# A change to a kernel

A Trainium2 kernel in Tile. Each change is traced through the code before it is run; then its result is given, and at the end why.

## The inputs

From the reference program:

~~~python
D_MODEL = 1024
BATCH = 1
SEQ = 1024
DEPTH = 1
SB_HEADS = 8
SB_HEAD_DIM = 128
SB_WIDTH = SB_HEADS * SB_HEAD_DIM
SB_BLOCK = 128
GDN_HEADS = 8
GDN_HEAD_DIM = 128
GDN_WIDTH = GDN_HEADS * GDN_HEAD_DIM
GDN_CONV = 4
GDN_CHUNK = 64
PEER_HEADS = 8
PEER_N_KEYS = 128
PEER_N_EXPERTS = PEER_N_KEYS * PEER_N_KEYS
PEER_D_KEY = 256
PEER_HALF = PEER_D_KEY // 2
PEER_TOPK = 16
PEER_TOKEN_BLOCK = 128
IN_WIDTH = 3 * SB_WIDTH + 3 * GDN_WIDTH + GDN_WIDTH + 2 * GDN_HEADS + 2 * D_MODEL
EPS = 1e-6
kernel_name = "hybrid_stickbreak_gdn_peer_block"
_drawn_inputs = setup_inputs
def setup_inputs(seed: int = 0) -> dict:
    key = jax.random.key(seed)
    ks = jax.random.split(key, 20)
    f32 = jnp.float32
    nrm = lambda k, shape, scale: jax.random.normal(k, shape, f32) * scale
    gain = lambda k, shape: 1.0 + 0.02 * jax.random.normal(k, shape, f32)
    dt = jnp.exp(jax.random.uniform(ks[7], (DEPTH, GDN_HEADS), f32, np.log(1e-3), np.log(1e-1)))
    return {
        "x": jax.random.normal(ks[0], (BATCH, SEQ, D_MODEL), f32),
        "mix_norm_w": gain(ks[1], (DEPTH, D_MODEL)),
        "w_in": nrm(ks[2], (DEPTH, D_MODEL, IN_WIDTH), D_MODEL ** -0.5),
        "sb_q_norm_w": gain(ks[3], (DEPTH, SB_HEAD_DIM)),
        "sb_k_norm_w": gain(ks[4], (DEPTH, SB_HEAD_DIM)),
        "gdn_conv_w": nrm(ks[5], (DEPTH, GDN_CONV, 3 * GDN_WIDTH), GDN_CONV ** -0.5),
        "gdn_a_log": jnp.log(jax.random.uniform(ks[6], (DEPTH, GDN_HEADS), f32, 1.0, 16.0)),
        "gdn_dt_bias": dt + jnp.log(-jnp.expm1(-dt)),
        "gdn_out_norm_w": gain(ks[8], (DEPTH, GDN_HEAD_DIM)),
        "w_branch_sb": nrm(ks[9], (DEPTH, SB_WIDTH, D_MODEL), SB_WIDTH ** -0.5),
        "w_branch_gdn": nrm(ks[10], (DEPTH, GDN_WIDTH, D_MODEL), GDN_WIDTH ** -0.5),
        "w_out": nrm(ks[11], (DEPTH, D_MODEL, D_MODEL), D_MODEL ** -0.5),
        "ffn_norm_w": gain(ks[12], (DEPTH, D_MODEL)),
        "peer_w_q": nrm(ks[13], (DEPTH, D_MODEL, PEER_HEADS * PEER_D_KEY), D_MODEL ** -0.5),
        "peer_keys1": nrm(ks[14], (DEPTH, PEER_HEADS, PEER_N_KEYS, PEER_HALF), PEER_HALF ** -0.5),
        "peer_keys2": nrm(ks[15], (DEPTH, PEER_HEADS, PEER_N_KEYS, PEER_HALF), PEER_HALF ** -0.5),
        "peer_u": nrm(ks[16], (DEPTH, PEER_N_EXPERTS, D_MODEL), D_MODEL ** -0.5),
        "peer_v": nrm(ks[17], (DEPTH, PEER_N_EXPERTS, D_MODEL), PEER_TOPK ** -0.5),
    }
def setup_inputs(seed=0):
    import zlib
    import numpy as np
    out = dict(_drawn_inputs(seed))
    spreads = {}
    factors = {'mix_norm_w': 2.896,
     'sb_q_norm_w': 7.777,
     'sb_k_norm_w': 7.49,
     'gdn_out_norm_w': 4.96,
     'ffn_norm_w': 24.874}
    for name, (base, spread) in spreads.items():
        noise = np.random.default_rng([zlib.crc32(name.encode()), seed]).standard_normal(out[name].shape)
        drawn = base * np.exp(spread * noise) if base else spread * noise
        out[name] = __import__('jax').numpy.asarray(drawn.astype(out[name].dtype))
    for name, factor in factors.items():
        out[name] = (out[name] * factor).astype(out[name].dtype)
    return out
~~~

## The kernel

This version passes the check below. Parts that the changes do not touch are left out, as marked.

~~~python
from contextlib import ExitStack, contextmanager
import numpy as np
import concourse.bass as bass
import concourse.tile as tile
from concourse import mybir
F32 = mybir.dt.float32
F32R = mybir.dt.float32r
BF16 = mybir.dt.bfloat16
I32 = mybir.dt.int32
U32 = mybir.dt.uint32
AF = mybir.ActivationFunctionType
OP = mybir.AluOpType
# ... lines 13 to 15 left out
P = 128
D = 1024
S = 1024
H = 8
TH = 512
NTB = TH // P
GT = 32
# ... lines 23 to 28 stand in the diff
C_BA = 7168
C_GS, C_GG = 7184, 8208
# ... lines 31 to 36 stand in the diff
        yield
        self.tc.cur_priority -= n
    def acts(self, ins):
        self.tc.stamp_issue_order_token(ins.ins, f"acttab{self.tok}")
    def back_to_exp(self):
        self.acts(self.nc.scalar.preload_act_table_set("natural_log_exp_and_others"))
        self.tok += 1
    def split(self, hi, lo, src, scale=None):
# ... lines 45 to 51 stand in the diff
    def mm3(self, out, l, r, first, last):
        mm = self.nc.tensor.matmul
        mm(out, l[0], r[0], start=first, stop=False)
        mm(out, l[0], r[1], start=False, stop=False)
        mm(out, l[1], r[0], start=False, stop=last)
    def rsqrt(self, out, x, pool, n):
# ... lines 58 to 60 left out
        nc.scalar.activation(a, a, AF.Exp, scale=-0.5)
# ... lines 62 to 64 left out
        nc.vector.tensor_scalar(b, b, -0.5, 1.5, op0=OP.mult, op1=OP.add)
        nc.vector.tensor_tensor(out, a, b, op=OP.mult)
    def load_w(self, src, c0, n=CB):
        hi = self.wp.tile([P, KD, n], F32R, name="w_hi")
        lo = self.wp.tile([P, KD, n], F32R, name="w_lo")
        for k0 in range(0, KD, 4):
            raw = self.wraw.tile([P, 4, n], F32, name="w_raw")
            self.nc.sync.dma_start(raw, src[k0 * P:(k0 + 4) * P, c0:c0 + n].rearrange("(k p) n -> p k n", p=P))
            for k in range(k0, k0 + 4, 2):
                self.split(hi[:, k:k + 2], lo[:, k:k + 2], raw[:, k - k0:k - k0 + 2])
        return hi, lo
# ... lines 76 to 84 left out
    def consts(self, cp, cg, cm, tp):
        nc, i = self.nc, self.i
        jp = tp.tile([P, P], I32, name="jp")
        nc.gpsimd.iota(jp, pattern=[[1, P]], base=0, channel_multiplier=-1)
        self.ident = cp.tile([P, P], F32, name="ident")
        nc.vector.tensor_scalar(self.ident, jp, 0.0, None, op0=OP.is_equal)
        self.identr = cm.tile([P, P], F32R, name="identr")
        nc.vector.tensor_scalar(self.identr, jp, 0.0, None, op0=OP.is_equal)
        self.strict = cm.tile([P, P], BF16, name="strict")
# ... lines 94 to 101 stand in the diff
        nc.vector.tensor_scalar(self.ntri, jp, 0.0, -1.0, op0=OP.is_le, op1=OP.mult)
        self.nones = cm.tile([P, P], F32R, name="nones")
        nc.vector.tensor_scalar(self.nones, jp, 1000.0, -1.0, op0=OP.is_le, op1=OP.mult)
        self.ones = cm.tile([P, P], F32, name="ones")
# ... lines 106 to 115 left out
        self.lev = []
        for l in range(7):
            m = cm.tile([P, P], BF16, name=f"lev{l}")
            nc.vector.tensor_single_scalar(jj, pp, l, op=OP.logical_shift_right)
            nc.vector.tensor_scalar(m, jj, 1.0, -1.0, op0=OP.is_equal, op1=OP.mult)
            nc.vector.tensor_tensor(m, m, self.strict, op=OP.mult)
            self.lev.append(m)
        def col(name, src, n):
            t = cm.tile([P, n], F32, name=name)
            nc.sync.dma_start(t, src)
            return t
        self.qw = col("qw", i["sb_q_norm_w"].rearrange("o p -> p o"), 1)
        nc.vector.tensor_scalar(self.qw, self.qw, float(P) ** -0.5, None, op0=OP.mult)
        self.kw = col("kw", i["sb_k_norm_w"].rearrange("o p -> p o"), 1)
        self.gow = col("gow", i["gdn_out_norm_w"].rearrange("o p -> p o"), 1)
        self.convw = cm.tile([P, 4, 24], F32, name="convw")
        for t in range(4):
            nc.sync.dma_start(self.convw[:, t], i["gdn_conv_w"][0, t].rearrange("(k p) -> p k", p=P))
        self.dtb = cm.tile([P, H], F32, name="dtb")
# ... lines 135 to 143 left out
        rows = tp.tile([P, 4], F32, name="rows")
# ... lines 145 to 192 left out
                ps2 = self.pmm.tile([P, 2, 2, P], F32, name="mm")
# ... lines 194 to 210 left out
            ps = self.pmm.tile([P, NTB, P], F32, name="mm")
# ... lines 212 to 218 left out
                ps2 = self.pmm.tile([P, 2, CB], F32, name="mm")
# ... lines 220 to 222 left out
    def sb_attend(self, half, head, q, kts, vs):
        nc, pool, mm = self.nc, self.ch, self.nc.tensor.matmul
        nb = len(kts)
        po = self.pc.tile([P, TH], F32, name="pc")
        pc = self.pc.tile([P, TH], F32, name="pc")
        for j in reversed(range(nb)):
            rel = j - (nb - NTB)
# ... lines 230 to 232 left out
            first, last = j == nb - 1, j == 0
# ... lines 234 to 237 left out
            nc.scalar.activation(t[:, c0:], t[:, c0:], AF.Exp, scale=-1.0)
            nc.scalar.activation(t[:, c0:], t[:, c0:], AF.Ln, bias=1.0)
            nc.vector.scalar_tensor_tensor(t[:, c0:], pz[:, c0:], 0.0, t[:, c0:], op0=OP.max, op1=OP.add)
            if diag:
                nc.vector.tensor_tensor(t[:, c0:d1], t[:, c0:d1], self.strict, op=OP.mult)
            hi = pool.tile([P, TH], F32R, name="sb_hi", bufs=3)
            lo = pool.tile([P, TH], F32R, name="sb_lo", bufs=3)
            self.split(hi[:, c0:], lo[:, c0:], t[:, c0:])
            mm(pz[:, c0:], self.ntri, hi[:, c0:], start=False, stop=True, skip_group_check=True)
            mm(pz[:, c0:], self.ntri, lo[:, c0:], start=False, stop=True, skip_group_check=True)
            if diag:
                mm(pz[:, c0:d1], self.identr, self.negr_strict, start=False, stop=True, skip_group_check=True)
            a = pool.tile([P, TH], F32, name="sb_a", bufs=3)
            if diag:
                nc.scalar.activation(a[:, c0:d1], pz[:, c0:d1], AF.Exp)
            if d1 < TH:
                nc.scalar.copy(a[:, d1:], pc[:, d1:])
                nc.vector.tensor_tensor(a[:, d1:], pz[:, d1:], a[:, d1:], op=OP.add)
                nc.scalar.activation(a[:, d1:], a[:, d1:], AF.Exp)
            mm(po[:, c0:], vs[j], a[:, c0:], start=first, stop=True, skip_group_check=True)
# ... lines 258 to 263 stand in the diff
    def sb_proj(self, half, hx, pair):
        nc = self.nc
        B = self.qkv.tile([P, 8, TH], F32, name="qkv")
# ... lines 267 to 291 left out
    def mixers(self, half, hx):
        tp = lambda name, bufs: self.tc.tile_pool(name=name, bufs=bufs, reuse_waits="tile")
        with self.tc.tile_pool(name="pj", bufs=2, side="right", reuse_waits="tile") as self.pj, tp("qkv", 2) as self.qkv, \
                tp("gg", 1) as gg:
            nxt = self.sb_proj(half, hx, 0)
            with tp("sc", 2) as self.ch:
                for pair in range(H // 2):
                    cur = nxt
                    with self.later(2000):
                        if pair < H // 2 - 1:
                            nxt = self.sb_proj(half, hx, pair + 1)
                        else:
                            G = self.gdn_gates(half, hx, gg)
# ... lines 305 to 316 left out
    def gdn_gates(self, half, hx, pool):
# ... lines 318 to 320 left out
        ps = self.pmm.tile([P, TH], F32, name="mm")[0:16]
# ... lines 322 to 325 left out
        ps = self.pmm.tile([P, NTB, 16], F32, name="mm")
# ... lines 327 to 336 left out
        nc.scalar.activation(e, e, AF.Exp, scale=-1.0)
        nc.scalar.activation(e, e, AF.Ln, bias=1.0)
        nc.vector.scalar_tensor_tensor(a, a, 0.0, e, op0=OP.max, op1=OP.add)
        nc.vector.tensor_tensor(g, a, self.nega[:, None, :].to_broadcast([P, NTB, H]), op=OP.mult)
        ps2 = self.pmm.tile([P, 2, n], F32, name="mm")
        nc.tensor.matmul(ps2[:, 0], self.tri_incl, f(g), start=True, stop=True)
        nc.tensor.matmul(ps2[:, 1], self.ones, f(g), start=True, stop=True)
        G = {"beta": beta}
        G["gc"], G["ngc"], G["wk"], G["eg"], G["egl"] = t("gc"), t("ngc"), t("wk"), t("eg"), t("egl")
        nc.vector.tensor_copy(f(G["gc"]), ps2[:, 0])
        nc.vector.tensor_scalar(f(G["ngc"]), ps2[:, 0], -1.0, None, op0=OP.mult)
# ... lines 348 to 354 left out
    def gdn_proj(self, half, hx, pair):
        nc, pool = self.nc, self.pj
        B = self.qkv.tile([P, 8, TH], F32, name="qkv")
        for n, col in enumerate((C_GQ, C_GK, C_GV, C_GZ)):
            w = self.load_w(self.i["w_in"][0], col + pair * CB)
            for h in range(2):
                ps = self.pmm.tile([P, TH], F32, name="mm")
# ... lines 362 to 365 left out
                else:
                    blk = n * H + pair * 2 + h
                    x = pool.tile([P, 2 * TH], F32, name="pj")[:, 0:3 + TH]
                    nc.vector.tensor_copy(x[:, 0:3], self.halo[:, blk])
                    nc.scalar.copy(x[:, 3:], ps)
                    nc.vector.tensor_copy(self.halo[:, blk], x[:, TH:TH + 3])
                    cw = lambda t: self.convw[:, t, blk:blk + 1]
                    nc.scalar.activation(y, ps, AF.Copy, scale=cw(3))
                    for t in range(3):
                        nc.vector.scalar_tensor_tensor(y, x[:, t:t + TH], cw(t), y, op0=OP.mult, op1=OP.add)
        self.acts(nc.scalar.activation(B, B, AF.Silu))
        self.back_to_exp()
        return [{nm: B[:, 2 * n + h] for n, nm in enumerate("qkvz")} for h in range(2)]
    def gdn_head(self, half, head, G, r):
        nc, pool, mm = self.nc, self.ch, self.nc.tensor.matmul
# ... lines 381 to 383 left out
        col = lambda nm, c: G[nm][:, c, head:head + 1]
        W = lambda nm, **kw: pool.tile([P, NTB, P], F32, name=nm, **kw)
# ... lines 386 to 388 left out
        for a, src in enumerate((qT, kT)):
            sq = W("g_TN").rearrange("p a b -> p (a b)")
            nc.scalar.activation(sq, src, AF.Square)
            for c in range(NTB):
                mm(pn2[:, a * 4 + c:a * 4 + c + 1], tb_sl(sq, c), self.ones[:, 0:1], start=True, stop=True)
        T = lambda nm: pool.tile([P, NTB], F32, name=nm)
        nrm = pool.tile([P, 8], F32, name="g_nrm")
        nc.vector.tensor_scalar(nrm, pn2, EPS, None, op0=OP.add)
        tq, tk = nrm[:, 0:4], nrm[:, 4:8]
        rk, rho, r2, br2, brr = T("g_rk"), T("g_rho"), T("g_r2"), T("g_br2"), None
        self.rsqrt(rk, tk, pool, NTB)
        nc.vector.tensor_tensor(rho, rk, tk, op=OP.mult)
        nc.vector.reciprocal(r2, tk)
        nc.vector.tensor_tensor(br2, r2, G["beta"][:, :, head], op=OP.mult)
# ... lines 403 to 412 stand in the diff
        MT = W("g_MT")
        for c in range(NTB):
            nc.vector.scalar_tensor_tensor(MT[:, c], pk[:, c], br2[:, c:c + 1], dec[:, c], op0=OP.mult, op1=OP.mult)
        M = W("g_M")
        p3 = pg()
# ... lines 418 to 429 stand in the diff
            lev = odd(self.lev[l])
            p4 = pg()
            for c in range(NTB):
                nc.tensor.transpose(p4[:, c], TT[:, c], self.ident)
            nc.scalar.copy(TN, p4)
            p5 = pg()[:, 0:2].rearrange("p c d -> p (c d)").rearrange("p (c d) -> p c d", c=NTB)
            for c in range(NTB):
                mm(p5[:, c], M[:, c], odd(TT[:, c]), start=True, stop=True)
            n = lev.shape[1]
            r4 = lambda a: a.rearrange("p c (b s) -> p c b s", s=1 << l)
            nc.vector.tensor_tensor(r4(X), r4(p5), lev[:, None].to_broadcast([P, NTB, n, 1 << l]), op=OP.mult)
            p6 = pg()[:, 0:2].rearrange("p c d -> p (c d)").rearrange("p (c d) -> p c d", c=NTB)
            for c in range(NTB):
# ... lines 443 to 448 stand in the diff
        at = W("g_at", bufs=1)
        nc.vector.tensor_tensor(at, pq, dec, op=OP.mult)
        kn, vn = W("g_kn", bufs=1), W("g_vn", bufs=1)
        p1 = pg()
        for c in range(NTB):
            nc.tensor.transpose(p1[:, c], tb_sl(kT, c), self.ident)
        for c in range(NTB):
            nc.scalar.activation(kn[:, c], p1[:, c], AF.Copy, scale=col("wk", c))
        p2 = pg()
        for c in range(NTB):
            nc.tensor.transpose(p2[:, c], tb_sl(vT, c), self.ident)
        for c in range(NTB):
            nc.scalar.activation(vn[:, c], p2[:, c], AF.Copy, scale=rho[:, c:c + 1])
        St = self.state[:, head]
        o = dec
        for c in range(NTB):
# ... lines 465 to 468 left out
            nc.vector.scalar_tensor_tensor(R, ps[:, 0], col("neg_eg", c), vn[:, c], op0=OP.mult, op1=OP.add)
            o1 = pool.tile([P, P], F32, name="g_o1")
            nc.scalar.activation(o1, ps[:, 1], AF.Copy, scale=col("eg", c))
            ps = self.pc.tile([P, P], F32, name="pc")
            mm(ps, TT[:, c], R, start=True, stop=True)
            u = pool.tile([P, P], F32, name="g_u")
            nc.scalar.activation(u, ps, AF.Copy, scale=br2[:, c:c + 1])
            ps = self.pc.tile([P, 2, P], F32, name="pc")
            mm(ps[:, 0], kn[:, c], u, start=True, stop=True)
# ... lines 478 to 483 stand in the diff
            nc.scalar.activation(jk, o[:, c], AF.Square, accum_out=m[:, c:c + 1])
        t2, fr = T("g_t2"), T("g_fr")
# ... lines 486 to 492 stand in the diff
        ot = sz
        nc.vector.scalar_tensor_tensor(ot, f(p7), self.gow, sz, op0=OP.mult, op1=OP.mult)
        nc.sync.dma_start(self.o_gdn[half][head], ot)
    def gate_logits(self, half, hx):
        nc = self.nc
        for br, gcol in enumerate((C_GS, C_GG)):
            for c in range(D // CB):
                w = self.load_w(self.i["w_in"][0], gcol + c * CB)
                for j in range(2):
                    ps = self.pmm.tile([P, TH], F32, name="mm")
                    self.proj_T(ps, w, hx, j)
# ... lines 504 to 509 stand in the diff
        for br, (osrc, wname) in enumerate(((self.o_sb, "w_branch_sb"), (self.o_gdn, "w_branch_gdn"))):
            o = [pool.tile([P, KD, TH], F32R, name=f"o{a}") for a in range(2)]
            for h in range(H):
                raw = pool.tile([P, TH], F32, name="o_raw", bufs=3)
                nc.sync.dma_start(raw, osrc[half][h])
                self.split(o[0][:, h], o[1][:, h], raw)
            for c in range(D // CB):
                wb = self.load_w(self.i[wname][0], c * CB)
                for j in range(2):
# ... lines 519 to 522 left out
                    pb = self.pmm.tile([P, TH], F32, name="mm")
                    self.proj_T(pb, wb, o, j)
                    if br == 0:
                        nc.vector.tensor_tensor(part[:, k], pb, th, op=OP.mult)
                    else:
# ... lines 528 to 533 stand in the diff
        for tb in range(NTB):
            t0 = half * TH + tb * P
            nc.sync.dma_start(x2[:, tb], self.i["x"][0, t0:t0 + P, :])
        for c in range(D // CB):
            w = self.load_w(self.i["w_out"][0], c * CB)
            for tb in range(NTB):
                if tb % 2 == 0:
                    ps2 = self.pmm.tile([P, 2, CB], F32, name="mm")
# ... lines 542 to 547 stand in the diff
        for t, nm in enumerate(("peer_keys1", "peer_keys2")):
            raw = kp.tile([P, H, P], F32, name="kraw", bufs=2)
            nc.sync.dma_start(raw, self.i[nm][0].rearrange("h n d -> n h d"))
            for h0 in range(0, H, 4):
                ps = self.pzt([P, 4, P])
                for h in range(4):
                    nc.tensor.transpose(ps[:, h], raw[:, h0 + h], self.ident)
                nc.scalar.copy(kt[:, h0:h0 + 4, t], ps)
        nc.sync.dma_start(self.keys_d, kt)
    def ffn_norm(self, half, x2, hx, pool):
        nc = self.nc
        wrow = pool.tile([P, D], F32, name="ffnw")
        nc.sync.dma_start(wrow, self.i["ffn_norm_w"].to_broadcast([P, D]))
        for tb in range(NTB):
            h2 = self.norm_T(hx, x2[:, tb], wrow, tb, pool)
            nc.sync.dma_start(self.h2_d[half * NTB + tb], h2)
            nc.sync.dma_start(self.x2_d[half * NTB + tb], x2[:, tb])
# ... lines 565 to 567 left out
    def norm_T(self, hx, x, wrow, tb, pool):
# ... lines 569 to 572 left out
        nc.vector.tensor_scalar(ss, ss, 1.0 / D, EPS, op0=OP.mult, op1=OP.add)
# ... lines 574 to 576 left out
        for k0 in range(0, KD, 4):
            ps = self.pzt([P, 4, P])
            for k in range(4):
                nc.tensor.transpose(ps[:, k], h[:, (k0 + k) * P:(k0 + k + 1) * P], self.ident)
            self.split(*[a[:, k0:k0 + 4, tb * P:(tb + 1) * P] for a in hx], ps)
# ... lines 582 to 589 left out
    def route(self, half, hx, pool):
        nc, mm = self.nc, self.nc.tensor.matmul
        K = 16
        v = [self.rb.tile([P, 2, H, K], F32, name="r_v", bufs=4) for _ in range(NTB)]
        ix = [self.rb.tile([P, 2, H, K], U32, name="r_ix", bufs=4) for _ in range(NTB)]
        for h in range(H):
            w = self.load_w(self.i["peer_w_q"][0], h * CB)
            q = []
            for t in range(2):
                ps = self.pmm.tile([P, TH], F32, name="mm")
                self.proj_T(ps, w, hx, t)
                qt = pool.tile([P, TH], F32, name="r_q", bufs=3)
                nc.scalar.copy(qt, ps)
                q.append(qt)
            for tb in range(0, NTB, 2):
# ... lines 605 to 608 left out
                           start=True, stop=True)
                s = pool.tile([P, 2, 2, P], F32, name="r_s", bufs=2)
                nc.scalar.copy(s, ps)
# ... lines 612 to 617 stand in the diff
        K = 16
        blk = half * NTB + tb
        B3 = [P, H, K]
        pool = self.rb
        cand = pool.tile([P, H, P], F32, name="r_scr")[:, :, 0:112]
        nc.vector.tensor_tensor(cand[:, :, 0:64].rearrange("p h (i j) -> p h i j", j=16),
                                v[:, 0, :, 0:4, None].to_broadcast([P, H, 4, 16]),
                                v[:, 1, :, None, :].to_broadcast([P, H, 4, 16]), op=OP.add)
        nc.vector.tensor_tensor(cand[:, :, 64:112].rearrange("p h (i j) -> p h i j", j=4),
                                v[:, 0, :, 4:16, None].to_broadcast([P, H, 12, 4]),
                                v[:, 1, :, None, 0:4].to_broadcast([P, H, 12, 4]), op=OP.add)
        cv = pool.tile(B3, F32, name="r_cv")
        c = pool.tile(B3, U32, name="r_c")
        for h in range(H):
            self.top16(cv[:, h], c[:, h], cand[:, h])
        g = self.gate[blk].rearrange("p (h k) -> p h k", k=K)
        nc.vector.tensor_tensor(g, cv, cv[:, :, 0:1].to_broadcast(B3), op=OP.subtract)
        nc.scalar.activation(g, g, AF.Exp)
        gs = pool.tile([P, H], F32, name="r_gs")
        nc.vector.tensor_reduce(gs, g, axis=AX.X, op=OP.add)
# ... lines 638 to 655 stand in the diff
                                       op0=OP.mult, op1=OP.add)
        HH = H // 2
        B4 = [P, HH, K, K]
        e = []
        for t in range(2):
            et = T(f"r_f{'ab'[t]}")
            for h0 in (0, HH):
                hs = slice(h0, h0 + HH)
                oh = pool.tile([P, D], F32, name="r_scr").rearrange("p (h k j) -> p h k j", h=HH, k=K)
                nc.vector.tensor_tensor(oh, tab[:, t, hs, None, :].to_broadcast(B4),
                                        fi[t][:, hs, :, None].to_broadcast(B4), op=OP.subtract)
                nc.vector.tensor_reduce(et[:, hs], oh, axis=AX.X, op=OP.min, apply_absolute_value=True)
            e.append(et)
        if blk in self.ef:
            for t in range(2):
                nc.vector.tensor_scalar(self.ef[blk][t].rearrange("p (h k) -> p h k", k=K), e[t], 256.0, None, op0=OP.mult)
            return
        x = self.expert[blk].rearrange("p (h k) -> p h k", k=K)
        nc.vector.scalar_tensor_tensor(e[0], e[0], float(P), e[1], op0=OP.mult, op1=OP.add)
        nc.vector.tensor_scalar(x, e[0], 256.0, None, op0=OP.mult)
    def gate_consts(self, pool):
        nc = self.nc
        self.R = pool.tile([P, GT, P], F32R, name="gt_R")
        nc.vector.tensor_tensor(self.R, self.sel[:, :, None].to_broadcast([P, GT, P]),
                                self.selv[:, None, :].to_broadcast([P, GT, P]), op=OP.mult)
        self.L = [pool.tile([P, P], F32R, name=f"gt_L{a}") for a in range(2)]
        for L in self.L:
            nc.vector.tensor_scalar(L, self.iota128, 0.0, 1.0, op0=OP.mult, op1=OP.add)
    def gate_table(self, n, blk, pool):
        nc, mm = self.nc, self.nc.tensor.matmul
        ps = self.pzt([P, 2, P])
        for a, src in enumerate((self.ef[blk][0], self.gate[blk])):
# ... lines 688 to 692 left out
        nc.vector.tensor_scalar(er[:, 0], self.ef[blk][1], -64.0, None, op0=OP.add)
        nc.vector.tensor_tensor(er[:, 1], er[:, 0].bitcast(F32), er[:, 0].bitcast(F32), op=OP.mult)
        R = 8
        for c in range(P // GT):
            L = self.L[c % 2]
            for a in range(2):
                nc.sync.dma_start(L[a * GT:(a + 1) * GT].bitcast(F32), er[c * GT:(c + 1) * GT, a].bitcast(F32))
            stg = pool.tile([P, P, GT], F32, name="gt_stg", bufs=2)
            for t0 in range(0, GT, R):
                t1 = c * GT + t0
                B = [P, R, P]
                o1 = pool.tile(B, F32, name="gt_o1", bufs=3)
                nc.vector.tensor_tensor(o1, self.iota128[:, None, :].to_broadcast(B),
                                        tr[:, 0, t1:t1 + R, None].to_broadcast(B), op=OP.is_equal)
                o2 = pool.tile(B, F32, name="gt_o2", bufs=3)
                gated = t1 // R % 2 == 0
                for u0 in range(0, R, 4):
                    pd = self.pz.tile([P, 4, P], F32, name="pz1")
                    mm(pd, L[0:3 * GT], self.R[0:3 * GT, t0 + u0:t0 + u0 + 4], start=True, stop=True)
                    if gated:
                        for u in range(4):
                            t = t1 + u0 + u
                            nc.scalar.activation(o2[:, u0 + u], pd[:, u], AF.Relu, scale=tr[:, 2, t:t + 1],
                                                 bias=tr[:, 1, t:t + 1])
                    else:
                        nc.scalar.activation(o2[:, u0:u0 + 4], pd, AF.Relu, scale=-1.0, bias=1.0)
                if not gated:
                    nc.vector.tensor_tensor(o1, o1, tr[:, 1, t1:t1 + R, None].to_broadcast(B), op=OP.mult)
                for u0 in range(0, R, 4):
                    pg = self.pc.tile([P, 4, P], F32, name="pc")
# ... lines 723 to 728 stand in the diff
        nb = len(blks)
        W = nb * P
# ... lines 731 to 737 stand in the diff
            up = pool(name="up", bufs=2)
            def prep(e1):
                raw = up.tile([P, D], F32, name="u_raw")
                nc.sync.dma_start(raw, U[e1 * P:(e1 + 1) * P, :])
                ut = [up.tile([P, KD, P], F32R, name=f"ut{a}") for a in range(2)]
                for k0 in range(0, KD, 4):
                    ps = self.pz.tile([P, 4, P], F32, name="pz0")
                    for k in range(4):
                        nc.tensor.transpose(ps[:, k], raw[:, (k0 + k) * P:(k0 + k + 1) * P], self.ident)
                    self.split(ut[0][:, k0:k0 + 4], ut[1][:, k0:k0 + 4], ps)
                return ut
            uts, acts, A, gts, Vs = [prep(0)], [], [], [], []
            def scores():
                e1 = len(acts)
                if e1 + 1 < NE1:
                    uts.append(prep(e1 + 1))
                ut = uts[e1]
                ps = self.pmm.tile([P, W], F32, name="mm")
# ... lines 756 to 760 left out
                act = up.tile([P, W], F32, name="u_act", bufs=NA)
                nc.scalar.activation(act, ps, AF.Gelu)
                acts.append(act)
            def weigh(vp):
                e1 = len(A)
# ... lines 766 to 772 stand in the diff
                self.split(a2[0], a2[1], act)
                A.append(a2)
            def values(vp):
                k = len(Vs)
# ... lines 777 to 786 stand in the diff
            with self.tc.tile_pool(name="gt", bufs=1, reuse_waits="tile") as gt:
                self.gate_consts(gt)
                for n, blk in enumerate(blks):
                    if blk >= NTB:
                        routes[blk - NTB]()
                    self.gate_table(n, blk, gt)
                    for e1 in range(PRE * n // nb, PRE * (n + 1) // nb):
                        scores()
            with self.later(20000):
                for blk in range(NTB, S // P):
                    if blk not in blks:
                        routes[blk - NTB]()
            gctx.close()
# ... lines 800 to 813 stand in the diff
                    ps = [self.pc.tile([P, 512], F32, name="pc") if n % 2 else self.pz.tile([P, 512], F32, name="pz1")
                          for n in range(nb)]
                for n in range(nb):
                    self.mm3(ps[n], [a[:, n * P:(n + 1) * P] for a in A[g * G + q]], Vs[k], q == 0, q == G - 1)
# ... lines 818 to 833 stand in the diff
        nc = self.nc
        n = H * 16
        self.row_bufs = [(self.gp, f"gb_row{k}") for k in range(4)]
        turn = 0
        for blk in blks:
            h2 = self.gp.tile([P, D], F32, name="gb_h2", bufs=1)
            nc.sync.dma_start(h2, self.h2_d[blk])
            act = self.gp.tile([P, n], F32, name="gb_act")
            ix = self.expert[blk]
            acc = None
            for p in range(2 * n):
                if p == n:
                    self.acts(nc.scalar.activation(act, act, AF.Gelu))
                    self.back_to_exp()
                    nc.vector.tensor_tensor(act, act, self.gate[blk], op=OP.mult)
                    acc = self.gp.tile([P, D], F32, name="gb_h2", bufs=1)
                    nc.sync.dma_start(acc, self.x2_d[blk])
                pool, name = self.row_bufs[turn % len(self.row_bufs)]
# ... lines 852 to 855 left out
                                             in_offset=bass.IndirectOffsetOnAxis(ap=ix[:, q:q + 1], axis=0))
                if p < n:
                    i = nc.vector.scalar_tensor_tensor(r, r, 1.0, h2, op0=OP.mult, op1=OP.mult, accum_out=act[:, q:q + 1])
# ... lines 859 to 873 stand in the diff
        if x2_in is None:
            self.mixers(half, hx)
            with tp("mo") as mo:
                mg = new_h()
                self.merge(half, mg, mo)
        hb = st.enter_context(tp("hb"))
        with tp("rt") as rt:
            with tp("fn") as fn:
# ... lines 882 to 884 left out
                if x2_in is None:
# ... lines 886 to 890 left out
            with tp("rq") as rq:
                routes = self.route(half, hf, rq)
                if half == 0 and x2_in is None:
# ... lines 894 to 897 left out
def block_kernel(tc, ins, out, x2_in=None, dense_blks=(2, 3, 6, 7), G=8):
    b = Block(tc, ins, out)
    b.dense_blks = list(dense_blks)
    nc = tc.nc
    with ExitStack() as ctx:
# ... lines 903 to 909 left out
        b.gl_d = [[[dr.tile([P, TH], F32, name=f"gl{a}{c}_{h}") for h in range(KD)] for c in range(2)] for a in range(2)]
        b.hd_d = {n: [dr.tile([P, KD, P], F32, name=f"hd{n}_{a}") for a in range(2)] for n in b.dense_blks if n < NTB}
        b.g_d = dr.tile([len(b.dense_blks) * P // GT, P, P, GT], F32, name="g_d")
        b.h2_d = [dr.tile([P, D], F32, name=f"h2d{a}") for a in range(S // P)]
        b.x2_d = [dr.tile([P, D], F32, name=f"x2d{a}") for a in range(S // P)]
# ... lines 915 to 923 left out
        with ExitStack() as rctx:
            right = lambda name, bufs: rctx.enter_context(tc.tile_pool(name=name, bufs=bufs, side="right"))
            cm = right("cm", 1)
# ... lines 927 to 930 left out
            with tc.tile_pool(name="ctmp", bufs=1) as tp:
                b.consts(cp, cg, cm, tp)
                hx = new_h()
                if x2_in is None:
                    b.norm_in(0, hx, tp)
                b.keys_T(tp)
            with ExitStack() as st:
                hf, hx, routes = b.half(0, hx, new_h, st, x2_in)
                with b.later(1000):
                    routes[0]()
                with b.later(6000):
# ... lines 942 to 952 stand in the diff
def kernel(**inputs):
    import concourse.bacc as bacc
    from concourse.bass_utils import run_bass_kernel_spmd
    nc = bacc.Bacc("TRN2", target_bir_lowering=False, num_devices=1)
    arrays, ins = {}, {}
    for name in _INS:
        a = np.ascontiguousarray(inputs[name])
        arrays[name] = a
        ins[name] = nc.dram_tensor(name, a.shape, mybir.dt.from_np(a.dtype), kind="ExternalInput").ap()
    out = nc.dram_tensor("out", (1, S, D), F32, kind="ExternalOutput").ap()
    with tile.TileContext(nc) as tc:
        block_kernel(tc, ins, out)
    return run_bass_kernel_spmd(nc, [arrays], core_ids=[0]).results[0]["out"]
~~~

## The check

Each version is built for the chip and then run in the instruction-level simulator with its race detector on. The run must end, and the outputs must be finite and agree with the reference within bounds. A version can fail by a data race, a semaphore race, a deadlock, NaN or inf, wrong values, a read of memory that it has not written, or a refusal by the build. The simulator fills memory that was never written with NaN and refuses most reads of bytes that still belong to an earlier tile. Tile gives a tile its slot at its first write; tiles of one tag take their slots in the order in which the code first writes them, while other ready work may be reordered; a deadlock over slots is found when the kernel is built.

## Change 1, to the kernel above

~~~diff
--- before.py
+++ after.py
@@ -23,6 +23,7 @@
 KD = D // P
 CB = 256
 EPS = 1e-6
+PACE = dict(sb=1.1, gdn=1.8, logits=2.5, merge=4.0, out=1.5, route=1.0, table=0, dense=5.0)
 NEG = -1e30
 C_Q, C_K, C_V = 0, 1024, 2048
 C_GQ, C_GK, C_GV, C_GZ = 3072, 4096, 5120, 6144
@@ -31,6 +32,7 @@
 class Block:
     def __init__(self, tc, ins, out):
         self.tc, self.nc, self.i, self.out, self.tok, self.turn = tc, tc.nc, ins, out, 0, 0
+        self.rows, self.due = None, 0.0
     @contextmanager
     def later(self, n):
         self.tc.cur_priority += n
@@ -45,7 +47,7 @@
         nc = self.nc
         if scale is None:
             nc.scalar.copy(hi, src)
-            self.last = nc.vector.tensor_tensor(lo, src, hi.bitcast(F32), op=OP.subtract)
+            nc.vector.tensor_tensor(lo, src, hi.bitcast(F32), op=OP.subtract)
         else:
             nc.scalar.activation(hi, src, AF.Copy, scale=scale)
             nc.vector.scalar_tensor_tensor(lo, src, scale, hi.bitcast(F32), op0=OP.mult, op1=OP.subtract)
@@ -94,8 +96,9 @@
         nc.vector.tensor_scalar(self.strict, jp, 0.0, None, op0=OP.is_gt)
         self.tri_incl = cm.tile([P, P], F32, name="tri_incl")
         nc.vector.tensor_scalar(self.tri_incl, jp, 0.0, None, op0=OP.is_ge)
-        self.neg_excl = cm.tile([P, P], BF16, name="neg_excl")
-        nc.vector.tensor_scalar(self.neg_excl, jp, 0.0, NEG, op0=OP.is_lt, op1=OP.mult)
+        self.negr_excl = cm.tile([P, NTB, P], F32R, name="negr_excl")
+        for c in range(NTB):
+            nc.vector.tensor_scalar(self.negr_excl[:, c], jp, 0.0, NEG, op0=OP.is_lt, op1=OP.mult)
         self.negr_strict = cm.tile([P, P], F32R, name="negr_strict")
         nc.vector.tensor_scalar(self.negr_strict, jp, 0.0, NEG, op0=OP.is_le, op1=OP.mult)
         self.ntri = cm.tile([P, P], F32R, name="ntri")
@@ -258,6 +261,7 @@
             if not last:
                 mm(pc[:, c0:], self.nones, hi[:, c0:], start=first, stop=True, skip_group_check=True)
                 mm(pc[:, c0:], self.nones, lo[:, c0:], start=False, stop=True, skip_group_check=True)
+            self.gather("sb")
         o = pool.tile([P, TH], F32, name="sb_a", bufs=3)
         nc.scalar.copy(o, po)
         nc.sync.dma_start(self.o_sb[half][head], o)
@@ -403,10 +407,10 @@
         px = pg()
         for c in range(NTB):
             mm(px[:, c], col("gc", c).to_broadcast([P, P]), self.ident, start=True, stop=True)
+        mm(f(px), self.identr, f(self.negr_excl), start=False, stop=True, skip_group_check=True)
         dec = W("g_dec")
-        nc.vector.tensor_tensor(dec, px, self.neg_excl[:, None, :].to_broadcast([P, NTB, P]), op=OP.add)
-        for c in range(NTB):
-            nc.scalar.activation(dec[:, c], dec[:, c], AF.Exp, bias=col("ngc", c))
+        for c in range(NTB):
+            nc.scalar.activation(dec[:, c], px[:, c], AF.Exp, bias=col("ngc", c))
         pk = pg()
         for c in range(NTB):
             mm(pk[:, c], tb_sl(kT, c), tb_sl(kT, c), start=True, stop=True)
@@ -418,12 +422,14 @@
         for c in range(NTB):
             nc.tensor.transpose(p3[:, c], MT[:, c], self.ident)
         nc.scalar.copy(M, p3)
-        lev = lambda l: self.lev[l][:, None, :].to_broadcast([P, NTB, P])
-        X, TT = MT, W("g_TT")
-        nc.vector.tensor_tensor(X, MT, lev(0), op=OP.mult)
-        nc.vector.tensor_tensor(TT, X, self.ident[:, None, :].to_broadcast([P, NTB, P]), op=OP.add)
-        TN = W("g_TN")
-        X = X[:, 0:2].rearrange("p c d -> p (c d)").rearrange("p (c d) -> p c d", c=NTB)
+        TT, TN = W("g_TT"), W("g_TN")
+        nc.scalar.copy(TT, self.ident[:, None, :].to_broadcast([P, NTB, P]))
+        odd = lambda a: a.rearrange("p (b o s) -> p b o s", o=2, s=1)[:, :, 1, 0]
+        o3 = lambda a: a.rearrange("p c (b o) -> p c b o", o=2)[:, :, :, 1]
+        to = o3(TT)
+        nc.vector.tensor_tensor(to, o3(MT), odd(self.lev[0])[:, None].to_broadcast([P, NTB, P // 2]), op=OP.mult)
+        nc.vector.tensor_tensor(to, to, odd(self.ident)[:, None].to_broadcast([P, NTB, P // 2]), op=OP.add)
+        X = MT[:, 0:2].rearrange("p c d -> p (c d)").rearrange("p (c d) -> p c d", c=NTB)
         for l in range(1, 7):
             odd = lambda a: a.rearrange("p (b o s) -> p b o s", o=2, s=1 << l)[:, :, 1]
             cmp = lambda a: a.rearrange("p c d -> p (c d)").rearrange("p (b s) -> p b s", s=1 << l)
@@ -443,6 +449,7 @@
                 mm(p6[:, c], TN[:, c], X[:, c], start=True, stop=True)
             to = odd(f(TT))
             nc.vector.tensor_tensor(to, cmp(p6), to, op=OP.add)
+            self.gather("gdn")
         pq = pg()
         for c in range(NTB):
             mm(pq[:, c], tb_sl(kT, c), tb_sl(qT, c), start=True, stop=True)
@@ -478,6 +485,7 @@
             mm(ps[:, 1], at[:, c], u, start=True, stop=True)
             nc.vector.scalar_tensor_tensor(St, St, col("egl", c), ps[:, 0], op0=OP.mult, op1=OP.add)
             nc.vector.tensor_tensor(o[:, c], ps[:, 1], o1, op=OP.add)
+            self.gather("gdn")
         m = T("g_m")
         jk = pool.tile([P, P], F32, name="g_o1")
         for c in range(NTB):
@@ -486,7 +494,8 @@
         nc.vector.tensor_scalar(t2, tq, EPS * P, None, op0=OP.mult)
         nc.vector.scalar_tensor_tensor(t2, m, 1.0 / P, t2, op0=OP.mult, op1=OP.add)
         self.rsqrt(fr, t2, pool, NTB)
-        nc.vector.tensor_tensor(o, o, fr[:, :, None].to_broadcast([P, NTB, P]), op=OP.mult)
+        for c in range(NTB):
+            nc.scalar.activation(o[:, c], o[:, c], AF.Copy, scale=fr[:, c:c + 1])
         p7 = pg()
         for c in range(NTB):
             nc.tensor.transpose(p7[:, c], o[:, c], self.ident)
@@ -504,6 +513,7 @@
                     y = self.pj.tile([P, 2 * TH], F32, name="pj")[:, 0:TH]
                     nc.scalar.copy(y, ps)
                     nc.sync.dma_start(self.gl_d[half][br][c * 2 + j], y)
+                    self.gather("logits")
     def merge(self, half, mg, pool):
         nc = self.nc
         part = pool.tile([P, KD, TH], F32, name="part")
@@ -528,6 +538,7 @@
                         nc.vector.tensor_tensor(th, pb, th, op=OP.mult)
                         nc.vector.tensor_tensor(th, th, part[:, k], op=OP.add)
                         self.split(mg[0][:, k], mg[1][:, k], th)
+                    self.gather("merge")
             self.back_to_exp()
     def out_proj(self, half, mg, x2):
         nc = self.nc
@@ -542,6 +553,7 @@
                 self.proj_N(ps2[:, tb % 2], w, mg, tb)
                 xa = x2[:, tb, c * CB:(c + 1) * CB]
                 nc.vector.tensor_tensor(xa, ps2[:, tb % 2], xa, op=OP.add)
+                self.gather("out")
     def keys_T(self, kp):
         nc = self.nc
         kt = kp.tile([P, H, 2, P], F32, name="kt")
@@ -612,6 +624,7 @@
                 for u in range(2):
                     for t in range(2):
                         self.top16(v[tb + u][:, t, h], ix[tb + u][:, t, h], s[:, u, t])
+                self.gather("route")
         return [lambda tb=tb: self.route_block(half, tb, v[tb], ix[tb]) for tb in range(NTB)]
     def route_block(self, half, tb, v, ix):
         nc = self.nc
@@ -638,18 +651,14 @@
         nc.vector.reciprocal(gs, gs)
         nc.vector.tensor_tensor(g, g, gs[:, :, None].to_broadcast(B3), op=OP.mult)
         T = lambda nm, dt=F32: pool.tile(B3, dt, name=nm)
-        a, b = T("r_a", U32), T("r_b", U32)
-        fa, fb, big, fi = T("r_fa"), T("r_fb"), T("r_big"), [T("r_i"), T("r_j")]
-        nc.vector.tensor_scalar(big, c, 64.0, None, op0=OP.is_ge)
-        for t, (o1, s1, o2, s2, off) in enumerate(((OP.logical_shift_right, 4, OP.logical_shift_right, 2, -12.0),
-                                                   (OP.bitwise_and, 15, OP.bitwise_and, 3, 0.0))):
-            nc.vector.tensor_single_scalar(a, c, s1, op=o1)
-            nc.vector.tensor_single_scalar(b, c, s2, op=o2)
-            nc.vector.tensor_copy(fa, a)
-            nc.vector.tensor_copy(fb, b)
-            nc.vector.scalar_tensor_tensor(fb, fb, off, fa, op0=OP.add, op1=OP.subtract)
-            nc.vector.tensor_tensor(fb, fb, big, op=OP.mult)
-            nc.vector.tensor_tensor(fi[t], fa, fb, op=OP.add)
+        a, b, fi = T("r_a", U32), T("r_b", U32), [T("r_i"), T("r_j")]
+        nc.vector.tensor_single_scalar(a, c, 4, op=OP.logical_shift_right)
+        nc.vector.tensor_single_scalar(b, c, 2, op=OP.logical_shift_right)
+        nc.vector.scalar_tensor_tensor(fi[0], b, -12.0, a, op0=OP.add, op1=OP.max)
+        nc.vector.tensor_single_scalar(a, c, 15, op=OP.bitwise_and)
+        nc.vector.tensor_single_scalar(b, c, 12, op=OP.bitwise_and)
+        nc.vector.scalar_tensor_tensor(fi[1], c, 64.0, b, op0=OP.is_ge, op1=OP.mult)
+        nc.vector.tensor_tensor(fi[1], a, fi[1], op=OP.subtract)
         tab = pool.tile([P, 2, H, K], F32, name="r_tab")
         nc.vector.scalar_tensor_tensor(tab.rearrange("p t h k -> p (t h) k"), ix.rearrange("p t h k -> p (t h) k"),
                                        1.0 / 256, self.iota16[:, None, :].to_broadcast([P, 2 * H, K]),
@@ -723,6 +732,7 @@
                     for u in range(u0, u0 + 4):
                         mm(pg[:, u - u0], o2[:, u], o1[:, u], start=True, stop=True)
                     nc.scalar.copy(stg[:, :, t0 + u0:t0 + u0 + 4], pg.rearrange("p t e -> p e t"))
+                self.gather("table")
             nc.sync.dma_start(self.g_d[(n * P + c * GT) // GT], stg)
     def dense(self, hx, blks, G, routes, gctx):
         nc, mm = self.nc, self.nc.tensor.matmul
@@ -731,7 +741,7 @@
         x0 = TH - W
         NE1 = P
         GQ = 4
-        LEAD, SL, PRE, NA, AB, VB, GB = 6, 0, 6, 6, 10, 6, 1
+        LEAD, SL, PRE, NA, AB, VB, GB = 6, 0, 8, 8, 10, 6, 1
         U, V = self.i["peer_u"][0], self.i["peer_v"][0]
         with ExitStack() as ctx:
             pool = lambda *a, **k: ctx.enter_context(self.tc.tile_pool(*a, reuse_waits="tile", **k))
@@ -766,7 +776,10 @@
                 act = acts[e1]
                 if e1 % GQ == 0:
                     gts.append(vp.tile([P, W // GT, GQ, GT], F32, name="d_g", bufs=GB))
-                    nc.sync.dma_start(gts[-1], self.g_d[:, :, e1:e1 + GQ, :].rearrange("c p q t -> p c q t"))
+                    nc_ = W // GT // (1 if e1 else nb)
+                    for c in range(0, W // GT, nc_):
+                        nc.sync.dma_start(gts[-1][:, c:c + nc_],
+                                          self.g_d[c:c + nc_, :, e1:e1 + GQ, :].rearrange("c p q t -> p c q t"))
                 a3 = act.rearrange("p (c t) -> p c t", t=GT)
                 nc.vector.tensor_tensor(a3, a3, gts[-1][:, :, e1 % GQ], op=OP.mult)
                 a2 = [vp.tile([P, W], F32R, name=f"d_a{a}", bufs=AB) for a in range(2)]
@@ -777,10 +790,9 @@
                 e1, dh = k // (2 * G) * G + k % G, k // G % 2
                 raw = up.tile([P, 2, 512], F32, name="v_raw")
                 nc.sync.dma_start(raw, V[e1 * P:(e1 + 2) * P, dh * 512:dh * 512 + 512].rearrange("(q p) d -> p q d", p=P))
-                for q in range(2):
-                    v2 = [vp.tile([P, 512], F32R, name=f"d_v{a}", bufs=VB) for a in range(2)]
-                    self.split(v2[0], v2[1], raw[:, q])
-                    Vs.append(v2)
+                v2 = [vp.tile([P, 2, 512], F32R, name=f"d_v{a}", bufs=VB // 2) for a in range(2)]
+                self.split(v2[0], v2[1], raw)
+                Vs.extend([[a[:, q] for a in v2] for q in range(2)])
             for n, blk in enumerate(b for b in blks if b < NTB):
                 for a in range(2):
                     nc.sync.dma_start(hx[a][:, :, x0 + n * P:x0 + (n + 1) * P].bitcast(F32), self.hd_d[blk][a])
@@ -800,14 +812,11 @@
             vp = pool(name="vp", bufs=2)
             acc = vp.tile([P, nb, D], F32, name="d_acc", bufs=1)
             gp2 = pool(name="gp2", bufs=1)
-            self.row_bufs += [(gp2, f"gb_row{4 + k}") for k in range(0)]
-            for n, blk in enumerate(blks):
-                nc.sync.dma_start(acc[:, n], self.x2_d[blk])
+            self.row_bufs += [(gp2, f"gb_row{4 + k}") for k in range(2)]
             for k in range(0, VB, 2):
                 values(vp)
             for k in range(LEAD):
                 weigh(vp)
-            paced = 0
             for k in range(2 * NE1):
                 g, dh, q = k // (2 * G), k // G % 2, k % G
                 if q == 0:
@@ -818,16 +827,18 @@
                     if q == G - 1:
                         sl = slice(dh * 512, dh * 512 + 512)
                         nc.vector.tensor_tensor(acc[:, n, sl], ps[n], acc[:, n, sl], op=OP.add)
+                if k == 1:
+                    for n, blk in enumerate(blks):
+                        nc.sync.dma_start(acc[:, n], self.x2_d[blk])
                 if k % 2 == 1:
                     if len(acts) < min(NE1, k // 2 + 1 + LEAD + SL):
                         scores()
                     if len(A) < NE1:
                         weigh(vp)
-                    n = int(4.8 * (k // 2 + 1)) - paced
-                    self.gather(n, self.last)
-                    paced += n
+                    self.gather("dense")
                     if len(Vs) < 2 * NE1:
                         values(vp)
+            del self.row_bufs[4:]
             for n, blk in enumerate(blks):
                 nc.sync.dma_start(self.out[0, blk * P:(blk + 1) * P, :], acc[:, n])
     def gather_rows(self, blks):
@@ -859,15 +870,26 @@
                 else:
                     i = nc.vector.scalar_tensor_tensor(acc, r, act[:, q:q + 1], acc, op0=OP.mult, op1=OP.add)
                 if self.anchor is not None:
-                    self.tc.add_manual_dep(i.ins, self.anchor.ins.name, mybir.DependencyInfo(
+                    self.tc.add_manual_dep(i.ins, self.anchor.name, mybir.DependencyInfo(
                         mybir.DependencyClass.NoSync, mybir.DependencyReason.DATA), reason="pace")
                 if p == 2 * n - 1:
                     nc.sync.dma_start(self.out[0, blk * P:(blk + 1) * P, :], acc)
                 yield
-    def gather(self, n, anchor=None):
-        self.anchor = anchor
-        for _ in range(n):
-            next(self.rows, None)
+    def gather(self, phase=None):
+        if self.rows is None:
+            return
+        if phase is None:
+            self.anchor = None
+            for _ in self.rows:
+                pass
+            return
+        self.due += PACE[phase]
+        ins = self.nc.cur_bb.bb.instructions
+        self.anchor = next(i for i in reversed(ins) if i.engine == mybir.EngineType.DVE)
+        with self.later(1000000):
+            while self.due >= 1:
+                self.due -= 1
+                next(self.rows, None)
     def half(self, half, hx, new_h, st, x2_in):
         nc, tc = self.nc, self.tc
         tp = lambda name, **k: tc.tile_pool(name=name, bufs=1, reuse_waits="tile", **k)
@@ -942,11 +964,9 @@
                     for f in routes[1:]:
                         f()
             b.rows = b.gather_rows([n for n in range(S // P) if n not in b.dense_blks])
-            with b.later(1000000):
-                b.gather(400)
             hf, hx, routes = b.half(1, hx, new_h, ctx, x2_in)
         b.dense(hf, b.dense_blks, G, routes, gctx)
-        b.gather(S * H * 16)
+        b.gather()
 _INS = ("x", "mix_norm_w", "w_in", "sb_q_norm_w", "sb_k_norm_w", "gdn_conv_w", "gdn_a_log", "gdn_dt_bias",
         "gdn_out_norm_w", "w_branch_sb", "w_branch_gdn", "w_out", "ffn_norm_w", "peer_w_q", "peer_keys1",
         "peer_keys2", "peer_u", "peer_v")
~~~

### Trace

1. Hunks in order.
- PACE, `self.rows`, `self.due`: Python state. `split` loses `self.last`.
- `neg_excl` BF16 [P,P] becomes `negr_excl` F32R [P,4,P], 2048 bytes per partition.
- `gather(phase)` calls are added in sb, gdn, logits, merge, out, route, table and dense.
- `px` gains a mask matmul with `start=False`. `dec` is now an Exp read straight from PSUM.
- The level-0 setup of `TT`, `X` and `TN` is rewritten. The `fr` scaling moves to ScalarE.
- The index arithmetic of `route_block` is rewritten.
- In dense: PRE and NA go to 8, the first `d_g` load is split, `d_v` tiles are paired, two `gp2` rows are added, and the `acc` load moves to k == 1.
- `gather` picks its anchor from the instruction list. The opening 400-row gather goes.

2. State names. Is `self.rows` tested before the generator exists? `__init__` sets None, and `if self.rows is None: return` closes half 0. After `b.rows = b.gather_rows(...)`, half 1 calls `gather("sb")` after one j step: due is 1.1, so one `next` runs. That creates `self.row_bufs` with four entries, before dense does `+=`. The printed uses of `self.last` are gone; the omitted lines cannot be checked.

3. Anchor. `next(i for i in reversed(ins) if i.engine == DVE)` looks back in the traced list. Each call follows vector work already traced, so the edge points backwards and makes no cycle. In gather_rows `i` is also a vector instruction, so it is a same-engine order edge. `add_manual_dep` now receives `self.anchor.name`, which fits a raw instruction.

4. The mask constant. With jp = column - row, `is_lt` 0 times NEG gives -1e30 below the diagonal and 0 elsewhere, in each of four blocks. `identr` and `negr_excl` are both F32R in SBUF. The output is 4*128 = 512 fp32 columns, 2048 bytes, which is one bank. The operands are legal.

5. How does `px` accumulate? The writes are:
`mm(px[:, c], col("gc", c).to_broadcast([P, P]), self.ident, start=True, stop=True)` for c = 0..3, then
`mm(f(px), self.identr, f(self.negr_excl), start=False, stop=True, skip_group_check=True)`.
All four blocks lie in one bank if `pg()` gives a [P,4,P] fp32 tile. Its definition is left out, but `f(px)` is the output of a single matmul, which may target only one bank, so the four blocks share it.
The Trainium skill's PSUM page says a first_mm matmul clears written bits over the entire 2 KiB bank in the quadrants written, not merely over its own columns. By hand:
- c=0: all bits cleared, columns 0..127 written and set.
- c=1: all bits cleared, 128..255 set; data in 0..127 stays, its bits are clear.
- c=2: only 256..383 set.
- c=3: only 384..511 set.
The mask matmul then has no first_mm. Columns 384..511 get gc + mask. Columns 0..383 have clear bits and are overwritten with the mask alone.

6. Does anything put the bits back? Nothing stands between the loop and the mask matmul, and TensorE runs its matmuls in program order. `skip_group_check=True` silences the group check. The sb code differs: in `po`, only the first matmul has `start=first`, and later ones rely on clear bits to overwrite. Here the data under clear bits is still wanted, so the loss is real.

7. What does the loss give? Intended: px[m,n] = gc[n], dec = exp(gc[n] - gc[m]) for n >= m, at most 1. For c = 0, 1, 2 px is now 0 for n >= m, so `activation(dec[:, c], px[:, c], AF.Exp, bias=col("ngc", c))` computes exp(-gc[m]). gc is an inclusive running sum over 128 tokens of g = nega * softplus; the decay is taken as A = exp(a_log), in 1..16, with negative sign (lines defining nega are left out).
Size: the projected a has a spread near 2.9, because `mix_norm_w` is scaled by 2.896, and dt_bias lies between about -6.9 and -2.25. The mean softplus is then roughly 0.2. With A around 8 the sum over 128 tokens is about -200; with A near 15 about -380. fp32 exp overflows beyond about 88.7, so late rows of many heads give +inf.

8. Follow the inf. `MT[:, c] = pk * br2 * dec` turns it into ±inf. Then `o3(MT)` times `odd(self.lev[0])` multiplies inf by 0 at unselected pairs, which is NaN, and `TT` takes it. TT feeds `mm(ps, TT[:, c], R)`, then `u`, the state and `o`. Masked positions hold exp(-1e30 + ngc) = 0 and are harmless. Even a head with small A that stays finite would have wrong decay.

9. Level 0 otherwise. `lev[0]` is nonzero only where row and column differ in bit 0 alone and column > row, so the column is odd. Writing odd columns as MT*lev0 + ident, with even columns from the ident copy, equals the old sum. `X` now aliases MT's first two blocks; MT was read by the transposes and by the level-0 multiply first, and Tile orders that overwrite. `TN` is written by `nc.scalar.copy(TN, p4)` before use.

10. `fr` scaling: per-partition scale `fr[:, c:c+1]` on block c matches the old broadcast.

11. Route: c=63: b-12 = 3, a = 3. c=59: 2 against 3, max 3. c=64: 4, 4. c=111: 15 against 6. Second index: c=111 gives 15 - 12 = 3; c=63 gives 15 - 0. Both are right and exact in fp32.

12. Dense. After PRE, acts is 8 with NA 8; weigh runs six. At k=5 the limit is 9, so acts[8] reuses slot 0, whose reader weigh(0) is traced. `d_v`: three paired slots; at k=1 the fourth pair takes slot 0 after both its readers were traced. `acc` is loaded at k=1, and first added at q=G-1=7. First `d_g` load: W//GT=16, pieces of 4, covering 0..15. `del self.row_bufs[4:]` restores four rows before the tail. The space total cannot be formed from the printed lines; growth is 4 KiB of `u_act`, about 8 KiB of rows and 1.8 KiB of constants.

13. Weighing. The bank-wide clear at `px` is certain on every schedule and is met in half 0's first GDN head. Its first visible form should be overflow in the Exp, then NaN; finite but wrong values are the alternative if the decay sums stayed small. A space refusal remains possible but is unsupported. The forecast is non-finite values.

Verdict before the run: it produces NaN or inf (chance of passing: 4 in 100).

### Result

The version produced NaN or inf.

~~~text
NonfiniteError: dt.float32@pz0_3658_set:[[512, 128], [1, 128]]_acted has 5460 nonfinite elements, 33.3251953125%
~~~

## Trying a fix

Step 5 found it. The message's 16384 elements are one [P, P] Exp result from a pz0 bank, likely px[:, c]. Its 5460 equals 104*105/2: rows 24 to 127 of the triangle n >= m, where exp(-gc[m]) overflows because gc[n] was overwritten.

~~~diff
--- before.py
+++ after.py
@@ -406,7 +406,7 @@
         nc.vector.tensor_tensor(br2, r2, G["beta"][:, :, head], op=OP.mult)
         px = pg()
-        for c in range(NTB):
-            mm(px[:, c], col("gc", c).to_broadcast([P, P]), self.ident, start=True, stop=True)
-        mm(f(px), self.identr, f(self.negr_excl), start=False, stop=True, skip_group_check=True)
+        mm(f(px), self.identr, f(self.negr_excl), start=True, stop=True, skip_group_check=True)
+        for c in range(NTB):
+            mm(px[:, c], col("gc", c).to_broadcast([P, P]), self.ident, start=False, stop=True, skip_group_check=True)
         dec = W("g_dec")
         for c in range(NTB):
~~~

The mask matmul now clears the bank once and sets all 512 columns; each gc matmul adds to its own 128. The kept triangle gets gc[n] - gc[m], at most about 0; the rest gives 0. No space is added. By the printed counts half 1 consumes about 358 rows and dense 640, under 1024, and blocks 4 and 5 start after their routes. A race or wrong values in the later, unreached hunks remain the risk. Chance of passing: 86 in 100.

The patched version passed the check.

The patch cures the fault: the passing run bears out that the gc terms now reach set bits in all four blocks, though the patched version was not run on a chip. It adds no order beyond TensorE's queue order and gives up no part of the change. The forecast's count of 358 rows rests partly on left-out callers and loop bounds, and the pass does not test it alone.

## Why change 1 failed

The deciding rule comes from the Trainium skill's PSUM page: on trn2 a first_mm matmul clears the written bits of its whole 2 KiB bank in the quadrants it writes, while the data stays, and a later matmul without it overwrites where the bit is clear. The earlier kernel was protected because it added `neg_excl` on VectorE, with no accumulation. By the page a chip loses gc in the same way and raises no error, so the harm is real.

The trace in hindsight. The cause was reached by the right route, and steps 5 and 7 decided it. Step 7 rested on an estimate of the decay and on left-out lines for `nega`, and step 5 inferred the layout behind the left-out `pg()` from the single matmul into `f(px)`. The failing run's count supports the overflow and the one-bank reading. In the reported block a sum past 88.7 by row 24 is over 3.5 per token over the first 25 rows, against a mean of about 3 behind "about -380" over 128 tokens; a steeper start in one block does not make that estimate false.

The failing run closes the open choice in step 13: the build did not refuse for space, and the values overflowed. The clear itself is met in "half 0's first GDN head", but the message does not name the head or the half, so it does not show whether the overflow came that early. The patched version keeps everything checked in steps 2, 3 and 9 to 12.

To carry over. Where matmuls accumulate in PSUM, as when an addition moves there from VectorE, list every `start=True` matmul into the same bank and quadrants, and check that none of them comes between a matmul and a later `start=False` matmul that must add to its result.
